# A change to a kernel

A Trainium2 kernel in raw Bass. Each change is traced through the code before it is run; then its result is given, and at the end why.

## The inputs

From the reference program:

~~~python
D_MODEL = 1024
BATCH = 1
SEQ = 512
DEPTH = 2
DEC_BATCH = 8
DEC_SEQ = 4
PAST_LEN = 2048
PAGE_SIZE = 128
N_A_LAYERS = DEPTH // 2
N_B_LAYERS = DEPTH - N_A_LAYERS
A_INNER = 2 * D_MODEL
A_HEADS = 4
A_HEAD_DIM = A_INNER // A_HEADS
A_QK_BLOCK = 4
CONV_W = 4
A_CHUNK = 64
A_PROJ_W = 4 * A_INNER + 2 * A_HEADS
B_HEADS = 16
B_KV_HEADS = 4
B_HEAD_DIM = D_MODEL // B_HEADS
B_GROUP = B_HEADS // B_KV_HEADS
B_WIDTH = B_HEADS * B_HEAD_DIM
N_BRANCH = 3
B_PROJ_W = 2 * B_WIDTH + N_BRANCH * B_HEADS
KV_PROJ_W = N_BRANCH * 2 * B_KV_HEADS * B_HEAD_DIM
ROPE_DIM = B_HEAD_DIM // 4
ROPE_THETA = 500000.0
CMP_LEN = 32
CMP_STRIDE = 16
CMP_HID = 2 * B_HEAD_DIM
SEL_BLOCK = 64
SEL_TOPN = 16
WINDOW = 512
Q_BLOCK = 128
FORCE_BONUS = 1e3
RMS_EPS = 1e-6
NEG = -1e30
kernel_name = "yoco_mlstm_nsa_decoder_step"
~~~

The reference program's inputs, by name, type and shape:

~~~text
x_prompt: float32 [1, 512, 1024]
x_sample: float32 [8, 4, 1024]
cache_kv_cmp: float32 [160, 128, 2, 4, 64]
cache_kv_sel: float32 [160, 128, 2, 4, 64]
cache_kv_win: float32 [8, 512, 2, 4, 64]
state_C: float32 [1, 8, 4, 512, 512]
state_n: float32 [1, 8, 4, 512]
state_m: float32 [1, 8, 4]
state_conv: float32 [1, 8, 3, 2048]
page_table: int32 [8, 16]
c_prompt: float32 [1, 1024]
c_sample: float32 [8, 1024]
a_norm_g: float32 [1, 1024]
a_ada_w: float32 [1, 1024, 3072]
a_ada_b: float32 [1, 3072]
a_w_in: float32 [1, 1024, 8200]
a_gate_b: float32 [1, 2, 4]
a_conv_w: float32 [1, 4, 2048]
a_conv_b: float32 [1, 2048]
a_wq: float32 [1, 512, 4, 4]
a_wk: float32 [1, 512, 4, 4]
a_hnorm_g: float32 [1, 4, 512]
a_skip: float32 [1, 2048]
a_w_out: float32 [1, 2048, 1024]
kv_norm_g: float32 [1024]
kv_ada_w: float32 [1024, 2048]
kv_ada_b: float32 [2048]
w_kv: float32 [1024, 1536]
kv_knorm_g: float32 [3, 64]
cmp_w1: float32 [2, 32, 64, 128]
cmp_b1: float32 [2, 128]
cmp_w2: float32 [2, 128, 64]
b_norm_g: float32 [1, 1024]
b_ada_w: float32 [1, 1024, 3072]
b_ada_b: float32 [1, 3072]
b_w_in: float32 [1, 1024, 2096]
b_qnorm_g: float32 [1, 64]
b_w_out: float32 [1, 1024, 1024]
~~~

## The kernel

This version passes the check below. Parts that the changes do not touch are left out, as marked.

~~~python
from contextlib import ExitStack
import concourse.bass as bass
import numpy as np
from concourse import mybir
from concourse.alu_op_type import AluOpType as ALU
F32 = mybir.dt.float32
I32 = mybir.dt.int32
ACT = mybir.ActivationFunctionType
AX = mybir.AxisListType
P = 128
D = 1024
KD = D // P
# ... lines 13 to 16 left out
TT = TP // P
AI, AH, AD = 2048, 4, 512
CW = 4
KH = AD // P
# ... lines 21 to 42 left out
def constants():
# ... lines 44 to 68 left out
    one9 = np.zeros((P, NS + 1)); one9[:, 0] = 1
# ... lines 70 to 94 left out
    both = np.arange(P)
# ... lines 96 to 109 left out
    at, cols = {}, 0
    order = [n for n in parts if n not in early] + list(early)
    for name in order:
        at[name] = (cols, parts[name][1])
        cols += parts[name][0].shape[1]
    return np.concatenate([parts[n][0] for n in order], 1), at, at[early[0]][0]
def allocator(nc, ctx, phase=""):
    def sb(name, shape, dt=F32):
        return ctx.enter_context(nc.sbuf_tensor(phase + name, list(shape), dt))
    def ps(name, shape):
        return ctx.enter_context(nc.psum_tensor(phase + name, list(shape), F32))
# ... lines 121 to 126 left out
    def sem(name):
        if not held:
            ctx.callback(give_back)
        held.append(nc.alloc_semaphore(phase + name))
        return held[-1]
    return sb, ps, sem
def hold(eng, sem, value, passed):
    eng.wait_ge(sem, value)
    eng.sem_inc(passed, 1)
def flat(ap, letters):
    return ap.rearrange(" ".join(letters) + " -> " + letters[0] + " (" + " ".join(letters[1:]) + ")")
def phase_inputs(nc, I, S):
    with ExitStack() as ctx:
        sb, ps, sem = allocator(nc, ctx, "start_")
# ... lines 141 to 158 left out
        bank = ps("bank", [P, 8, 512])
        (s_const, s_c, s_vec, s_x, s_conv, s_gw, s_n0, s_m0) = [sem(n) for n in (
            "const_in", "c_in", "vec_in", "x_in", "conv_in", "gate_in", "n0_in", "m0_in")]
        ada_in = [sem("ada_in0"), sem("ada_in1")]
        vec_t, vec_ok, c_tr, c_ok = sem("vec_transposed"), sem("vec_copied"), sem("c_transposed"), sem("c_copied")
        x_tr, x_ok = sem("x_transposed"), sem("x_copied")
        ada_mm, ada_cp, ada_tr, ada_ok = sem("ada_products"), sem("ada_copied"), sem("ada_transposed"), sem("ada_taken")
        pe_passed = sem("pe_passed")
        cv_tr, cv_ok = sem("conv_transposed"), sem("conv_copied")
        sq_ok, sum_ok, std_ok, rstd_ok = sem("squared"), sem("sums"), sem("std"), sem("rstd_ok")
        xn_ok, h_ok, hs_ok = sem("x_normed"), sem("h_prompt"), sem("h_sample")
        g_mm, g_li, g_abs, g_ln, g_rows, g_exp = [sem(n) for n in (
            "gate_products", "gate_raw", "gate_abs", "gate_log", "gate_rows", "gate_exp")]
        col_tr, col_ok, mb_mm, mb_ok, mb_exp = [sem(n) for n in (
            "columns_transposed", "columns_copied", "max_spread", "max_copied", "old_weights")]
        out_m, spill, next_in = sem("m_out"), sem("x_spilled"), sem("next_in")
        C = S.C
# ... lines 176 to 179 left out
        def _(sp):
# ... lines 181 to 197 left out
            for name, pairs in (("a_ada_w", 3), ("kv_ada_w", 2), ("b_ada_w", 3)):
                w = I[name] if len(I[name].shape) == 2 else I[name].rearrange("o k n -> (o k) n")
                w = w.rearrange("(k p) n -> p k n", p=P)
                with sp.Fori(0, pairs) as i:
                    for s in range(2):
                        sp.wait_ge(ada_mm, (i + done) * 2 + s + 1)
                        sp.dma_start(ada_w[:, s, :, :], w[:, :, bass.ds(i * 1024 + s * 512, 512)]).then_inc(
# ... lines 205 to 209 left out
            for s, region in ((0, 0), (1, 1)):
                sp.wait_ge(ada_mm, 2 + 15 + s)
                sp.dma_start(ada_w[:, s, :, :], w_next[:, :, region * AI:region * AI + AD]).then_inc(next_in, 16)
# ... lines 213 to 225 left out
        def _(pe):
            pe.sem_inc(ada_mm, 2)
# ... lines 228 to 313 left out
        def _(act):
# ... lines 315 to 321 left out
            act.dma_start(S.n0[1:, :], I["state_n"].rearrange("o n h d -> (o n) (h d)")).then_inc(s_n0, 16)
            act.sem_inc(ada_cp, 2)
# ... lines 324 to 358 left out
        def _(dve):
            dve.sem_inc(ada_ok, 2)
            dve.sem_inc(ada_tr, 2)
# ... lines 362 to 380 left out
            def ada(first, end, norms):
                with dve.Fori(first, end) as i:
                    for s in range(2):
                        dve.wait_ge(ada_tr, i * 2 + s + 3)
                        dve.tensor_tensor(S.ada[:, bass.ds(i * 8 + 4 * s, 4), :],
                                          bank[:, 4 + s, 0:36].rearrange("p (m n) -> p m n", m=4),
                                          bc(S.vec[:, bass.ds(i * 8 + 4 * s, 4)], 2, 9), ALU.add).then_inc(ada_ok, 1)
# ... lines 388 to 397 left out
            dve.tensor_tensor(hs, hs, bc(S.ada[:, 0:8, 1:], 3, TS_), ALU.add).then_inc(hs_ok, 1)
            ada(3, 5, ((1, 32, 72),))
            dve.wait_ge(g_mm, 1)
            for g, b, r in ((0, 2, LI), (1, 6, LF)):
                dve.tensor_scalar(rows[:, r, 0:TP], bank[0:AH, b, :], gate_b[:, g:g + 1], None, ALU.add)
                last = dve.tensor_scalar(rows[:, r, TP:T], bank[0:AH, 3, SS * (g + 1):SS * (g + 2)], gate_b[:, g:g + 1], None,
                                         ALU.add)
# ... lines 405 to 408 left out
            dve.tensor_tensor_scan(rows[:, B, :], C("keep"), rows[:, LF, :], 0.0, ALU.mult, ALU.add)
# ... lines 410 to 418 left out
            dve.tensor_tensor_scan(m_ext[:, 0:T], C("cut"), rows[:, V, :], -BIG, ALU.add, ALU.max)
            dve.tensor_copy(m_ext[:, T:], m0[:, 1:])
            dve.drain()
            dve.tensor_tensor(rows[:, LN, :], m_ext[:, 0:T], rows[:, B, :], ALU.add)
# ... lines 423 to 435 left out
            dve.tensor_copy(S.w_old9[:, :], bank[0:9, 7, 64:64 + AH])
# ... lines 437 to 447 left out
def phase_mlstm(nc, I, S):
    with ExitStack() as ctx:
        sb, ps, sem = allocator(nc, ctx, "mlstm_")
# ... lines 451 to 457 left out
        v = sb("v", [P, TT, AD]); vs = sb("vs", [P, AD])
        og = sb("og", [P, TT, AD]); ogs = sb("ogs", [SS, AD])
        kw = sb("kw", [P, TT, AD]); kwd = sb("kwd", [P, P])
# ... lines 461 to 463 left out
        cring = sb("cring", [P, 3, KH, AD])
        cg = sb("cg", [P, KH, 27])
        cur = sb("cur", [P, 3, 5]); curv = sb("curv", [P, 7, KH]); cur_old = sb("cur_old", [P, NS])
        den = sb("den", [P, 5]); ssum = sb("ssum", [P, 5]); junk = sb("junk", [P, AD])
        xs_e = sb("xs_e", [SS, SS]); st_s = sb("st_s", [SS, SS])
        bank = ps("bank", [P, 8, 512])
# ... lines 470 to 473 left out
        strips = flat(kt[:, :, :], "pkt")[:, 0:AD]
        o_strips = flat(acc[:, :, :], "pkx")[:, 0:AD]
        names = """sts_ok xc_mm xc_ok hist_ok acc_ok xconv_ok v_mm v_ok conv_tr convst_ok cg_ok
            z_mm z_ok o_mm o_ok bd_ok q_mm q_ok qks_mm qs_ok k_mm k_ok kw_mm kw_ok s_mm st_ok
            ss_mm decay_arg decay_ok den_mm num_mm num_ok cp_mm cp_ok n_mm n_ok kwn_ok outer_mm c_new nums_mm strips_ok vs_mm vs_ok os_mm os_ok
            total_mm hx_ok sum_ok hn_ok hns_ok hn_tr hn_used hns_tr hns_used act_ok""".split()
        E = {n: sem(n) for n in names}
        w_in = [sem("w_in0"), sem("w_in1")]
        c_in = [sem(f"c_in{i}") for i in range(3)]
        c_out, c_free, conv_free, act_free = [sem(n) for n in ("c_out", "c_free", "conv_free", "act_free")]
        outs, conv_out, act_out, next_in, rep_in = [sem(n) for n in ("small_out", "conv_out", "act_out", "next_in", "rep_in")]
        pool_passed, pe_passed = sem("pool_passed"), sem("pe_passed")
        convst = sb("convst", [27, AD])
        C = S.C
        PAIR = 2 * KH
        RING = NS + 1
        LOADS = [[n for n in range(NS) if n % 3 == s] for s in range(3)]
        big = ([(E["xc_ok"], 4, i) for i in range(4)] + [(E["v_ok"], 5, i) for i in range(4)]
# ... lines 492 to 506 stand in the diff
        w_dram = I["a_w_in"][0].rearrange("(k p) n -> p k n", p=P)
        c_dram = I["state_C"].rearrange("o n h (k p) e -> p (o n h) k e", p=P)
        cs_dram = I["o_Cs"].rearrange("o n h (k p) e -> p (o n h) k e", p=P)
        cp_dram = I["o_Cp"].rearrange("o n h (k p) e -> p (o n h) k e", p=P)
        @block.sync
        def _(sp):
# ... lines 513 to 515 left out
            for slot in w_in:
                sp.sem_inc(slot, 16)
            def load(h, slot, region, busy, count):
                sp.wait_ge(busy, count)
                sp.dma_start(win[:, slot, :, :], w_dram[:, :, bass.ds(h * AD + region * AI, AD)]).then_inc(w_in[slot], 16)
            def of_head(h):
                load(h, 0, 3, E["xc_mm"], h * 4 + 4)
                load(h, 1, 2, E["v_mm"], h * 5 + 5)
                for n in range(NS):
                    sp.wait_ge(c_free, h * RING + n + 1)
                    sp.dma_start(cring[:, n % 3, :, :], c_dram[:, bass.ds(h + n * AH, 1), :, :].rearrange(
                        "p a k e -> p (a k) e")).then_inc(c_in[n % 3], 16)
            with sp.Fori(0, AH - 1) as h:
                of_head(h)
                load(h + 1, 0, 0, E["z_mm"], h * PAIR + PAIR)
                load(h + 1, 1, 1, E["o_mm"], h * 5 + 5)
            of_head(AH - 1)
            wo = I["a_w_out"][0].rearrange("(k p) n -> p k n", p=P)
            for slot, (busy, n) in enumerate(((E["z_mm"], PAIR), (E["o_mm"], 5))):
                sp.wait_ge(busy, AH * n)
                sp.dma_start(S.stage[:, slot * KD * 512:(slot + 1) * KD * 512].rearrange("p (k n) -> p k n", k=16),
                             wo[:, :, slot * 256:(slot + 1) * 256]).then_inc(next_in, 16)
            sp.wait_ge(next_in, 32)
            sp.wait_ge(rep_in, 16 * (KH - 1))
            sp.wait_ge(E["n_ok"], AH + 1)
            sp.dma_start(I["o_np"].rearrange("o n h d -> (o n) (h d)"), S.n0[0:1, :]).then_inc(outs, 16)
            sp.dma_start(I["o_ns"].rearrange("o n h d -> (o n) (h d)"), S.n0[1:, :]).then_inc(outs, 16)
            sp.wait_ge(outs, 32)
        @block.gpsimd
        def _(pool):
            pool.sem_inc(c_free, 3)
            pool.sem_inc(conv_free, 1)
            pool.sem_inc(act_free, 1)
            with pool.Fori(0, AH) as h:
                hold(pool, E["sts_ok"], h + 1, pool_passed)
                hist = xpad[:, :, XW:].rearrange("p k (n x) -> p k n x", n=NS)
                c0 = S.conv0[:, bass.ds(h * (KH * 24), KH * 24)].rearrange("p (k n j) -> p k n j", k=KH, n=NS)
# ... lines 553 to 560 left out
                pool.dma_start(I["o_convp"][0, 0, :, bass.ds(h * AD, AD)], convst[0:3, :]).then_inc(conv_out, 16)
                pool.dma_start(I["o_convs"].rearrange("o n j c -> (o n j) c")[:, bass.ds(h * AD, AD)],
# ... lines 563 to 565 left out
                for n in range(NS):
                    if n > 1:
                        hold(pool, E["outer_mm"], h * 32 + 4 * (n - 1), pool_passed)
                    pool.tensor_scalar(kwn[:, n % 2, :], kwd[:, :], C("seq_of")[:, n:n + 1], None, ALU.mult).then_inc(
# ... lines 570 to 572 left out
                    if n > 0:
                        hold(pool, E["c_new"], h * 32 + 4 * n, pool_passed)
                        pool.dma_start(cs_dram[:, bass.ds(h + (n - 1) * AH, 1), :, :].rearrange("p a k e -> p (a k) e"),
# ... lines 576 to 578 left out
                pool.dma_start(cs_dram[:, bass.ds(h + (NS - 1) * AH, 1), :, :].rearrange("p a k e -> p (a k) e"),
                               cring[:, (NS - 1) % 3, :, :]).then_inc(c_out, 16)
                hold(pool, c_out, h * (16 * RING) + 16 * NS, c_free)
                hold(pool, E["cp_ok"], h * 4 + 4, pool_passed)
                pool.dma_start(cp_dram[:, bass.ds(h, 1), :, :].rearrange("p a k e -> p (a k) e"),
                               cring[:, NS % 3, :, :]).then_inc(c_out, 16)
                hold(pool, E["act_ok"], h + 1, pool_passed)
                pool.dma_start(S.act_scratch[:, bass.ds(h * KH, KH), :], szt[:, :, :]).then_inc(act_out, 16)
                hold(pool, c_out, h * (16 * RING) + 16 * RING, c_free)
                hold(pool, act_out, h * 16 + 16, act_free)
        @block.tensor
        def _(pe):
            ident = C("ident")
            with pe.Fori(0, AH) as h:
                def take_big(kind, i=0):
                    p = AT[kind] + i
                    if p >= 4:
                        s, n, at = big[p - 4]
                        pe.wait_ge(s, h * n + at + 1)
                    else:
                        pe.wait_ge(E["hn_used"], h * 4 + p + 1)
                    return bank[:, p % 4, :]
                def take_small(kind, i=0):
                    p = SMALL[kind] + i
                    if p >= 2:
                        s, n, at = small[p - 2]
                        pe.wait_ge(s, h * n + at + 1)
                    else:
                        pe.wait_ge(E["n_ok"] if p == 0 else E["hns_used"], h + 1)
                    return bank[:, 4 + p % 2, :]
                pe.wait_ge(w_in[0], h * 32 + 16)
                for i in range(KH):
                    for o, at in ((take_big("xc", i), 0), (take_small("xc", i), HALF)):
                        for k in range(KD):
                            last = pe.matmul(o[:, 0:HALF], win[:, 0, k, i * P:(i + 1) * P], S.h[:, k, at:at + HALF],
                                             start=(k == 0), stop=(k == KD - 1))
# ... lines 615 to 621 left out
                pe.wait_ge(w_in[1], h * 32 + 16)
                sample_strips(take_small("vs"), 1, E["vs_mm"])
# ... lines 624 to 629 left out
                pe.matmul(take_small("vfold"), C("fold4"), strips, start=True, stop=True).then_inc(E["v_mm"], 1)
                pe.wait_ge(E["cg_ok"], h + 1)
                o = take_small("conv")
# ... lines 633 to 637 left out
                o_s = take_small("qks")
# ... lines 639 to 643 left out
                for j, (kind, mm) in enumerate((("q", E["q_mm"]), ("k", E["k_mm"]))):
                    for i in range(KH):
                        o = take_big(kind, i)
                        pe.matmul(o, bd[:, j, i, :], xconv[:, i, 0:TP], start=True, stop=True).then_inc(mm, 1)
                o = take_small("kwd")
# ... lines 649 to 651 left out
                for a in range(TT):
                    o = take_big("kw", a)
# ... lines 654 to 657 left out
                def gate_z(j):
                    i, half = j // 2, j % 2
                    o = take_small("z", j)
# ... lines 661 to 664 left out
                def gate_o(i):
                    o = take_small("o", i)
# ... lines 667 to 673 left out
                def state(n):
                    pe.wait_ge(c_in[n % 3], h * 16 * len(LOADS[n % 3]) + 16 * (LOADS[n % 3].index(n) + 1))
                    if n == 0:
                        pe.wait_ge(E["qs_ok"], h + 1)
                    for k in range(KH):
                        last = pe.matmul(bank[k * SS:(k + 1) * SS, 6, :], qn[:, k, n * SS:(n + 1) * SS], cring[:, n % 3, k, :],
                                         start=(n == 0), stop=(n == NS - 1), skip_group_check=True)
                    last.then_inc(E["nums_mm"], 1)
                    pe.wait_ge(E["kwn_ok"], h * 8 + n + 1)
                    if n == 0:
                        pe.wait_ge(E["v_ok"], h * 5 + 5)
                    for k in range(KH):
                        o = take_big("outer", n * KH + k)
                        pe.matmul(o, kwn[k * SS:(k + 1) * SS, n % 2, :], vs[k * SS:(k + 1) * SS, :], start=True,
                                  stop=True).then_inc(E["outer_mm"], 1)
                pe.wait_ge(w_in[0], h * 32 + 32)
                for j in range(PAIR):
                    gate_z(j)
                    if j % 2 == 1:
                        state(j // 2)
                pe.wait_ge(w_in[1], h * 32 + 32)
                sample_strips(take_small("os"), 1, E["os_mm"])
                for i in range(TT):
                    gate_o(i)
                    state(TT + i)
# ... lines 699 to 701 left out
                o = take_small("ss")
# ... lines 703 to 711 left out
                hold(pe, E["sts_ok"], h + 2, pe_passed)
# ... lines 713 to 726 left out
                for a in range(TT):
                    o = take_big("num", a)
                    for s in range(a + 1):
                        w = st[:, XE[s] + (a - s) * P:XE[s] + (a - s + 1) * P]
# ... lines 731 to 748 stand in the diff
                    for a in range(TT):
                        last = pe.transpose(o[:, a * P:(a + 1) * P], og[:, a, i * P:(i + 1) * P], ident)
                    last.then_inc(E["hn_tr"], 1)
                o = take_small("hns")
                hold(pe, E["hns_ok"], h + 1, pe_passed)
# ... lines 754 to 759 stand in the diff
                act.wait_ge(E["sts_ok"], h + 1)
                for i in range(KH):
                    act.wait_ge(E["xc_mm"], h * 4 + i + 1)
                    second = bank[:, b_small("xc", i), 0:HALF]
                    act.copy(xpad[:, i, CW - 1:CW - 1 + HALF], bank[:, b_big("xc", i), 0:HALF])
# ... lines 765 to 769 left out
                act.copy(strips, bank[:, b_small("vs"), :]).then_inc(E["vs_ok"], 1)
# ... lines 771 to 779 left out
                act.copy(convst[:, :], bank[0:27, b_small("conv"), :]).then_inc(E["convst_ok"], 1)
# ... lines 781 to 783 left out
                for i in range(KH):
                    act.wait_ge(E["k_mm"], h * 4 + i + 1)
                    act.mul(kt[:, i, 0:TP], bank[:, b_big("k", i), :], AD ** -0.5).then_inc(E["k_ok"], 1)
# ... lines 787 to 790 left out
                for j in range(PAIR):
                    act.wait_ge(E["z_mm"], h * PAIR + j + 1)
                    at = j % 2 * HALF
                    act.activation(szt[:, j // 2, at:at + HALF], bank[:, b_small("z", j), 0:HALF], ACT.Silu).then_inc(E["z_ok"], 1)
                act.wait_ge(E["os_mm"], h + 1)
                act.copy(o_strips, bank[:, b_small("os"), :]).then_inc(E["os_ok"], 1)
                for i in range(TT + 1):
                    act.wait_ge(E["o_mm"], h * 5 + i + 1)
                    o = bank[:, b_small("o", i), :]
                    if i < TT:
                        act.activation(og[:, i, :], o, ACT.Sigmoid).then_inc(E["o_ok"], 1)
                    else:
                        act.activation(ogs[:, :], o[0:SS, :], ACT.Sigmoid).then_inc(E["o_ok"], 1)
# ... lines 804 to 808 left out
                act.activation(ssum[0:SS, TT:TT + 1], ssum[0:SS, TT:TT + 1], ACT.Sqrt, scale=1.0 / AD,
# ... lines 810 to 814 left out
                act.activation(ssum[:, 0:TT], ssum[:, 0:TT], ACT.Sqrt, scale=1.0 / AD, bias=C("eps")[:, 0:1]).then_inc(
                    E["sum_ok"], 1)
                act.wait_ge(c_free, h * RING + RING)
                for i in range(KH):
                    act.wait_ge(E["cp_mm"], h * 4 + i + 1)
                    act.copy(cring[:, NS % 3, i, :], bank[:, b_big("cp", i), :]).then_inc(E["cp_ok"], 1)
        @block.vector
        def _(dve):
            dve.memset(qn[:, :, :], 0.0)
            dve.drain()
            dve.sem_inc(E["sts_ok"], 1)
            dve.sem_inc(E["n_ok"], 1)
            dve.sem_inc(E["hns_used"], 1)
            dve.sem_inc(E["hn_used"], 4)
            with dve.Fori(0, AH) as h:
                dve.tensor_copy(cur[:, :, 0:TT], S.cols[:, bass.ds(h, 1), :, 0:TT].rearrange("p o j a -> p (o j) a"))
                dve.tensor_copy(cur[0:SS, :, TT:TT + 1], S.cols[0:SS, bass.ds(h, 1), :, TT:TT + 1].rearrange(
                    "p o j a -> p (o j) a"))
                dve.tensor_copy(cur_old[:, :], S.w_old[:, bass.ds(h, 1), :].rearrange("p o n -> p (o n)"))
                dve.tensor_copy(curv[:, :, :], S.vec[:, 88:200].rearrange("p (r k) -> p r k", k=16)[:, :, bass.ds(h * KH, KH)])
                for j in range(2):
                    dve.tensor_tensor(bd[:, j].rearrange("p k (g c) -> p k g c", c=4),
                                      bc(S.wq[:, j, bass.ds(h * KH, KH), :], 2, 32),
# ... lines 838 to 842 left out
                for j in range(CW):
                    for i in range(KH):
                        if j == 0:
                            dve.tensor_scalar(acc[:, i, 0:w], xpad[:, i, 0:w], curv[:, 0, i:i + 1], None, ALU.mult)
                        else:
                            dve.scalar_tensor_tensor(acc[:, i, 0:w], xpad[:, i, j:j + w], curv[:, j, i:i + 1],
                                                     acc[:, i, 0:w], ALU.mult, ALU.add)
# ... lines 850 to 855 left out
                dve.tensor_copy(vs[:, :], bank[:, b_small("vfold"), :]).then_inc(E["v_ok"], 1)
                dve.wait_ge(E["cg_ok"], h + 1)
                for s in range(TT):
                    dve.tensor_scalar(xe[:, XE[s]:XE[s] + TP - s * P], S.mb[:, bass.ds(h, 1), s * P:TP].rearrange("p o t -> p (o t)"),
                                      cur[:, 0, s:s + 1], 0.0, ALU.subtract, ALU.max)
                dve.tensor_scalar(xs_e[:, :], S.mb[0:SS, bass.ds(h, 1), TP:T].rearrange("p o t -> p (o t)"), cur[0:SS, 0, TT:TT + 1], 0.0,
# ... lines 862 to 864 left out
                o = bank[:, b_small("qks"), 0:KH * SS].rearrange("p (k s) -> p k s", k=KH)
                dve.tensor_copy(qt[:, :, TP:T], o)
                dve.tensor_scalar(kt[:, :, TP:T], bank[:, b_small("qks"), KH * SS:2 * KH * SS].rearrange("p (k s) -> p k s", k=KH),
                                  AD ** -0.5, None, ALU.mult)
                o4 = o.rearrange("p k (n t) -> p k n t", n=NS)
                qd = qn[:, :, :].rearrange("p k (n x) -> p k n x", n=NS)[:, :, :, 0:TS_]
                for k in range(KH):
                    dve.tensor_tensor(qd[:, k], o4[:, k], S.w_inter[:, bass.ds(h, 1), :].rearrange(
# ... lines 873 to 875 left out
                n0h = S.n0t[:, bass.ds(h * (KH * 9), KH * 9)].rearrange("p (k n) -> p k n", k=KH)[:, :, 1:9]
# ... lines 877 to 880 left out
                dve.tensor_copy(cur[:, 1, TT:TT + 1], S.cols[:, bass.ds(h, 1), 1, TT:TT + 1].rearrange("p o a -> p (o a)"))
                dve.drain()
                dve.wait_ge(E["kw_mm"], h * 5 + 1)
                dve.tensor_scalar(kwd[:, :], bank[:, b_small("kwd"), 0:P], AD ** -0.5, cur[:, 1, TT:TT + 1], ALU.mult,
                                  ALU.mult).then_inc(E["kw_ok"], 1)
                for i in range(TT):
                    dve.wait_ge(E["kw_mm"], h * 5 + i + 2)
                    dve.tensor_scalar(kw[:, i, :], bank[:, b_big("kw", i), :], AD ** -0.5, cur[:, 1, i:i + 1], ALU.mult,
# ... lines 889 to 894 left out
                for n in range(NS):
                    for k in range(KH):
                        dve.wait_ge(E["outer_mm"], h * 32 + n * KH + k + 1)
                        c = cring[:, n % 3, k, :]
                        dve.scalar_tensor_tensor(c, c, cur_old[:, n:n + 1], bank[:, b_big("outer", n * KH + k), :],
                                                 ALU.mult, ALU.add).then_inc(E["c_new"], 1)
                dve.wait_ge(E["ss_mm"], h + 1)
                dve.tensor_tensor(st_s[:, :], bank[0:SS, b_small("ss"), 0:SS], xs_e[:, :], ALU.mult)
# ... lines 903 to 907 left out
                dve.drain().then_inc(E["sts_ok"], 1)
# ... lines 909 to 927 left out
                for a in range(TT):
                    dve.wait_ge(E["num_mm"], h * 4 + a + 1)
                    dve.scalar_tensor_tensor(og[:, a, :], bank[:, b_big("num", a), :], den[:, a:a + 1], og[:, a, :],
# ... lines 931 to 937 left out
                    dve.tensor_scalar(xconv[:, i, :], xconv[:, i, :], curv[:, 6, i:i + 1], None, ALU.mult)
                dve.wait_ge(E["sum_ok"], h * 2 + 2)
                dve.reciprocal(ssum[:, 0:TT], ssum[:, 0:TT])
                dve.drain()
# ... lines 942 to 953 stand in the diff
                                             xconv[:, i, 0:TP], ALU.mult, ALU.add).then_inc(E["hn_used"], 1)
                dve.wait_ge(E["hns_tr"], h + 1)
                for i in range(KH):
                    last = dve.scalar_tensor_tensor(xconv[:, i, TP:T], bank[:, b_small("hns"), i * SS:(i + 1) * SS],
                                                    curv[:, 5, i:i + 1], xconv[:, i, TP:T], ALU.mult, ALU.add)
# ... lines 959 to 964 stand in the diff
    dve.tensor_tensor(t, x, x, ALU.mult)
    dve.drain()
    s = ss[0:rows, 0:tiles * heads]
    dve.tensor_reduce(s, t.rearrange("p a h d -> p (a h) d"), AX.X, ALU.add)
# ... lines 969 to 987 left out
    dve.tensor_tensor(x2, parts[2], parts[3], ALU.add)
    dve.drain()
def phase_project(nc, I, S):
    with ExitStack() as ctx:
        sb, ps, sem = allocator(nc, ctx, "proj_")
# ... lines 993 to 995 left out
        at = KD * T + (TT + 1) * BW
# ... lines 997 to 1002 left out
        ss = sb("ss", [P, 5 * 8])
        rstd = sb("rstd", [P, T])
        norm_g = sb("norm_g", [P, 4, BD])
        strips = sb("strips", [P, 512])
# ... lines 1007 to 1013 stand in the diff
        C = S.C
        chunks = [("kv", b) for b in range(3)] + [("q", b) for b in range(2)] + [("z", b) for b in range(2)]
        items = ([(E["kv_ok"], b * 5 + a + 1) for b in range(3) for a in range(TT)]
                 + [(E["q_ok"], b * 5 + a + 1) for b in range(2) for a in range(TT)] + [(E["z_ok"], i + 1) for i in range(8)]
                 + [(E["g_ok"], i + 1) for i in range(5)])
        n_before = {"kv": 0, "q": 12, "z": 20, "g": 28}
        trs = ([("k", br, pr) for br in (1, 2) for pr in range(2)] + [("ks",)] + [("q", hp) for hp in range(8)] + [("qs",)])
        block = ctx.enter_context(nc.Block())
        def bank_of(kind, i):
            return bank[:, (n_before[kind] + i) % 4, :]
        @block.sync
        def _(sp):
            wo = I["a_w_out"][0].rearrange("(k p) n -> p k n", p=P)
            slot_k16 = [wring[:, s, :].rearrange("p (k n) -> p k n", k=16) for s in range(2)]
# ... lines 1028 to 1030 left out
            sp.dma_start(S.x1[:, :, :], S.x_scratch).then_inc(E["x_in"], 16)
            for slot in w_in:
                sp.sem_inc(slot, 16)
            sp.dma_start(flat(norm_g[:, 0:3, :], "pad"), I["kv_knorm_g"].rearrange("a d -> (a d)").partition_broadcast(P)).then_inc(
                E["small_in"], 16)
# ... lines 1036 to 1044 stand in the diff
                    ("q", 1): (E["q_mm"], 10)}
            for c, (kind, b) in enumerate(chunks):
                if c < 2:
                    sp.wait_ge(E["wo_mm"], 4 + 2 * (c + 1))
                else:
                    sp.wait_ge(*done[chunks[c - 2]])
                if kind != "z":
                    src = (w_kv if kind == "kv" else w_b)[:, :, b * 512:(b + 1) * 512]
                    sp.dma_start(slot_k8[c % 2], src).then_inc(w_in[c % 2], 16)
                else:
                    for g in range(G):
                        for h in range(2):
                            src = w_b[:, :, bass.ds(BW + b * 512 + (h * G + g) * BD, BD)]
                            sp.dma_start(slot_k8[c % 2][:, :, bass.ds((g * 2 + h) * BD, BD)], src).then_inc(w_in[c % 2], 16)
            sp.dma_start(I["o_win_s"][:, 0:WIN - TS_].rearrange("n r c h d -> n (r c h d)"),
                         I["cache_kv_win"][:, TS_:].rearrange("n r c h d -> n (r c h d)")).then_inc(E["win_copy"], 16)
# ... lines 1061 to 1089 left out
            sp.wait_ge(E["win_copy"], 16)
            sp.wait_ge(E["rows_in"], 16 * 2 * BKV)
        @block.gpsimd
        def _(pool):
            pool.memset(S.kv[:, TT, :, :], 0.0).then_inc(E["zero_ok"], 1)
# ... lines 1095 to 1097 left out
            pool.memset(qn[:, TT, :], 0.0).then_inc(E["zero_ok"], 1)
        @block.tensor
        def _(pe):
            ident = C("ident")
            for s in range(2):
                pe.wait_ge(w_in[s], 16)
            for k in range(16):
                if k % KH == 0:
                    pe.wait_ge(act_parts[k // KH], 16)
                for b in range(4):
# ... lines 1108 to 1122 stand in the diff
            pe.wait_ge(E["x_new"], 8)
            for k in range(KD):
                pe.wait_ge(E["sq_ok"], k + 1)
                for half in range(2):
                    last = pe.matmul(bank[:, 4 + half, 0:HALF], C("ones"), xn[:, k, half * HALF:(half + 1) * HALF],
                                     start=(k == 0), stop=(k == KD - 1))
            last.then_inc(E["sums"], 1)
            def take(kind, i):
                p = n_before[kind] + i
                if p >= 4:
# ... lines 1133 to 1139 stand in the diff
                    pe.wait_ge(E["h_bs_ok"], 1)
                h = h_kv if kind == "kv" else h_b
                if kind != "z":
                    mm = E["kv_mm"] if kind == "kv" else E["q_mm"]
                    for a in range(TT):
                        o = take(kind, b * TT + a)
# ... lines 1146 to 1150 left out
                        if a == 1:
                            if c == 0:
                                pe.wait_ge(E["h_kvs_ok"], 1)
                            else:
                                pe.wait_ge(E["strip_ok"], c)
# ... lines 1156 to 1159 left out
                            last.then_inc(E["strip_mm"], 1)
                    pe.wait_ge(E["strip_ok"], c + 1)
# ... lines 1162 to 1184 left out
            for j, it in enumerate(trs):
# ... lines 1186 to 1195 left out
                elif it[0] == "ks":
# ... lines 1197 to 1200 left out
                elif it[0] == "q":
# ... lines 1202 to 1208 left out
        def _(act):
# ... lines 1210 to 1227 left out
            def strip_out(c):
                act.wait_ge(E["strip_mm"], c + 1)
                if c > 0:
                    act.wait_ge(E["kv_mm"] if c <= 3 else E["q_mm"], 5 * c if c <= 3 else 5 * (c - 3))
                act.copy(strips[:, :], bank[:, 6, :]).then_inc(E["strip_ok"], 1)
            for c in range(3):
                strip_out(c)
            for n in range(2):
                act.wait_ge(E["k_sum"], n + 1)
                act.activation(ss[:, 0:20], ss[:, 0:20], ACT.Sqrt, scale=1.0 / BD, bias=C("eps")[:, 0:1]).then_inc(
                    E["k_root"], 1)
            act.wait_ge(E["zero_ok"], 2)
# ... lines 1240 to 1247 left out
            def q_root(n):
                act.wait_ge(E["q_sum"], n + 1)
                act.activation(ss[:, 0:40], ss[:, 0:40], ACT.Sqrt, scale=1.0 / BD, bias=C("eps")[:, 0:1]).then_inc(
# ... lines 1251 to 1275 left out
        def _(dve):
            dve.wait_ge(E["x_in"], 16)
            with dve.Fori(0, 2) as i:
                for b in range(4):
                    dve.wait_ge(E["wo_mm"], i * 4 + b + 1)
# ... lines 1281 to 1290 left out
                    dve.tensor_tensor(x, x, t, ALU.add).then_inc(E["x_new"], 1)
# ... lines 1292 to 1297 left out
            for j, (h, sh, ok) in enumerate(((h_kv, 24, E["h_kvs_ok"]), (h_b, 40, E["h_bs_ok"]))):
# ... lines 1299 to 1302 left out
                dve.tensor_tensor(hs, hs, bc(S.ada[:, sh:sh + 8, 1:], 3, TS_), ALU.add).then_inc(ok, 1)
            dve.wait_ge(E["zero_ok"], 1)
# ... lines 1305 to 1321 left out
def compress_pe(pe, E, it, M, piece, xt, hid, w1, w2, kcv, bank, ident, weights_in=0, between=None):
    for c in range(2):
# ... lines 1324 to 1340 left out
        if weights_in and c == 0:
            pe.wait_ge(E["w_in"], weights_in)
# ... lines 1343 to 1356 left out
def compress_act(act, E, it, M, xt, hid, b1, ss, bank, eps, between=None):
# ... lines 1358 to 1373 left out
    act.activation(ss[0:M - 1, 0:BKV], ss[0:M - 1, 0:BKV], ACT.Sqrt, scale=1.0 / BD, bias=eps[0:M - 1, 0:1]).then_inc(
        E["kc_root"], 1)
def compress_dve(dve, E, it, M, xt, kcv, ss, tmp, g, C, bank, between=None, last_piece=None):
# ... lines 1377 to 1400 left out
def load_blocks(pool, I, blk, name, out, loaded):
    src = I[name].rearrange("g (m p) c h d -> (g m) (p c h d)", p=CST)
    pool.indirect_dma_start(out, None, src, bass.IndirectOffsetOnAxis(ap=blk[:, 0:1], axis=0)).then_inc(loaded, 16)
def phase_prompt(nc, I, S):
    with ExitStack() as ctx:
        sb, ps, sem = allocator(nc, ctx, "prompt_")
# ... lines 1407 to 1417 left out
        ss = sb("ss", [P, 8])
# ... lines 1419 to 1426 left out
        bank = ps("bank", [P, 8, 512])
        names = (COMPRESS_SEMS + """ rows_in page_in w_in kct_tr kct_ok vcr_in vcr_zero sc_mm max_ok exp_ok p_ok tr pt_a pt_d
            pv_mm o_ok b1_in b1_tr c_arg c_exp c_ok coef_ok spill""").split()
        E = {n: sem(n) for n in names}
        C = S.C
# ... lines 1432 to 1449 left out
        def _(sp):
            sp.dma_start(b1r[:, :], I["cmp_b1"]).then_inc(E["b1_in"], 16)
            for c in range(2):
                sp.dma_start(S.w1[:, c], I["cmp_w1"][c].rearrange("(k q) d e -> (q d) k e", q=2)).then_inc(E["w_in"], 16)
                sp.dma_start(S.w2[:, c], I["cmp_w2"][c]).then_inc(E["w_in"], 16)
            sp.dma_start(S.kg0[:, :], I["kv_knorm_g"][0].partition_broadcast(P)).then_inc(E["w_in"], 16)
# ... lines 1456 to 1493 left out
        def _(pe):
# ... lines 1495 to 1543 left out
            def values(u):
# ... lines 1545 to 1547 left out
                if g == "c":
                    pe.sem_inc(E["pv_mm"], 1)
# ... lines 1550 to 1552 left out
                if first and m >= 2:
                    pe.wait_ge(E["o_ok"], m - 1)
# ... lines 1555 to 1577 left out
        def _(act):
# ... lines 1579 to 1607 left out
            for u in range(N + 4):
# ... lines 1609 to 1616 left out
                if u - 4 in last_of_pair:
                    pr, g = last_of_pair[u - 4]
                    act.wait_ge(E["pv_mm"], u - 3)
                    act.copy(S.ot[:, pr * G + g, 0:TP], bank[:, o_bank(pr, g), :]).then_inc(E["o_ok"], 1)
# ... lines 1621 to 1715 left out
def phase_sample(nc, I, S):
    with ExitStack() as ctx:
        sb, ps, sem = allocator(nc, ctx, "sample_")
        M = PAST // CST
        R = BH * TS_
# ... lines 1721 to 1735 left out
        at = 0
# ... lines 1737 to 1761 left out
        ss = sb("ss", [P, 8])
        bank = ps("bank", [P, 8, 512])
# ... lines 1764 to 1766 left out
        E = {n: sem(n) for n in names}
        C = S.C
# ... lines 1769 to 1774 left out
        last = Fills(BACK_KEYS + BACK_P, *last_at)
# ... lines 1776 to 1790 left out
        def _(sp):
            win_src = I["cache_kv_win"].rearrange("n (a p) c h d -> n p a (c h d)", p=P)
            sp.dma_start(winr[:, :, :], win_src[0:1].rearrange("o p a c -> p (o a) c")).then_inc(E["win_in"], 16)
            with sp.Fori(1, NS) as n:
                sp.wait_ge(E["pv_mm"], n)
                sp.dma_start(winr[:, :, :], win_src[bass.ds(n, 1)].rearrange("o p a c -> p (o a) c")).then_inc(E["win_in"], 16)
# ... lines 1797 to 2083 left out
        def _(dve):
# ... lines 2085 to 2097 left out
            def attend(seg, n, with_next):
# ... lines 2099 to 2115 left out
                dve.tensor_tensor(s[:, HW:HW + SS], bank[:, 10 % 3, HW + SS:HW + 2 * SS], hidden, ALU.add).then_inc(E["out_d"], 1)
# ... lines 2117 to 2132 left out
                dve.tensor_tensor(imp[:, :], bank[:, 4, 0:NSEL], C("forced"), ALU.add).then_inc(E["top_in"], 1)
# ... lines 2134 to 2190 left out
                dve.tensor_reduce(o_all[:, bass.ds(n, 1), :].rearrange("p o d -> p (o d)"),
                                  acc[:, :, :, :].rearrange("p b h d -> p d (b h)"), AX.X, ALU.add).then_inc(E["o2_ok"], 1)
# ... lines 2193 to 2203 left out
def phase_output(nc, I, S):
    with ExitStack() as ctx:
        sb, ps, sem = allocator(nc, ctx, "out_")
# ... lines 2207 to 2209 left out
        bank = ps("bank", [P, 8, 512])
        names = "x_in prod mm x_new tr y_ok outs".split()
        E = {n: sem(n) for n in names}
        C = S.C
# ... lines 2214 to 2283 left out
        S = Shared()
        S.const, S.n_late = sb("const", [P, n_late]), n_late
        def C(name):
            at, shape = const_at[name]
            w = int(np.prod(shape[1:]))
            table, at = (S.const, at) if at < n_late else (S.const1, at - n_late)
            ap = table[0:shape[0], at:at + w]
            if len(shape) == 3:
                ap = ap.rearrange("p (a b) -> p a b", a=shape[1])
            return ap
        S.C = C
        S.x_scratch = nc.dram_tensor("x_scratch", (P, KD, T), F32, kind="Internal").ap()
        S.act_scratch = nc.dram_tensor("act_scratch", (P, AI // P, T), F32, kind="Internal").ap()
        S.g_scratch = nc.dram_tensor("g_scratch", (SS, 3 * BH), F32, kind="Internal").ap()
        S.g_rows = nc.dram_tensor("g_rows", (P // 2, NS, 3), F32, kind="Internal").ap()
        S.stage = sb("stage", [P, 2 * KD * 512])
        S.blocks = sb("blocks", [P, NS], I32)
        S.blk = sb("blk", [P, 1], I32)
        S.vec = sb("vec", [P, 200])
        S.ada = sb("ada", [P, 64, NS + 1])
        S.gs = sb("gs", [P, 3, KD, NS + 1])
# ... lines 2305 to 2309 left out
            S.n0 = sb("n0", [NS + 1, AI]); S.n0t = sb("n0t", [P, 144])
            S.mb = sb("mb", [P, AH, T]); S.m0b = sb("m0b", [P, AH, NS])
            S.w_inter = sb("w_inter", [P, AH, SS]); S.w_old = sb("w_old", [P, AH, NS])
            S.w_old9 = sb("w_old9", [NS + 1, AH]); S.w_cur = sb("w_cur", [NS + 1, 1])
# ... lines 2314 to 2319 left out
        S.x1 = sb("x1", [P, KD, T])
        S.sz = sb("sz", [P, KD, T])
        S.qs = sb("qs", [P, 2, G, SS])
        S.kts = sb("kts", [P, 2, 2, SS])
        S.area = sb("area", [P, 3 * KD, T])
        area = flat(S.area[:, :, :], "pkt")
        S.ot = S.area[:, 0:KD, :]
        n_w1 = 2 * 16 * P
        S.w1 = area[:, KD * T:KD * T + n_w1].rearrange("p (c k e) -> p c k e", c=2, k=16)
        S.spare = area[:, KD * T + n_w1:]
        S.grow = sb("grow", [P, NS, 3])
        S.g_dup = [S.g_rows.rearrange("(h t) n b -> h t n b", t=TS_)[:, t] for t in range(TS_)]
        S.kvs = sb("kvs", [SS, 3 * 2 * BKV * BD])
        S.kg0 = sb("kg0", [P, BD])
        S.b1 = sb("b1", [P, 2]); S.w2 = sb("w2", [P, 2, BD])
# ... lines 2335 to 2348 left out
    arrays, I = {}, {}
# ... lines 2350 to 2352 left out
        I[name] = nc.dram_tensor(f"in_{name}", a.shape, mybir.dt.from_np(a.dtype), kind="ExternalInput").ap()
    table, at, n_late = constants()
# ... lines 2355 to 2357 left out
        I[name] = nc.dram_tensor(name, shape, F32, kind="ExternalOutput").ap()
# ... lines 2359 to 2361 left out
~~~

## The check

Each version is built for the chip and then run in the instruction-level simulator with its race detector on. The run must end, and the outputs must be finite and agree with the reference within bounds. A version can fail by a data race, a semaphore race, a deadlock, NaN or inf, wrong values, a read of memory that it has not written, or a refusal by the build. The simulator fills memory that was never written with NaN and refuses most reads of bytes that still belong to an earlier tile.

## Change 1, to the kernel above

~~~diff
--- before.py
+++ after.py
@@ -492,15 +492,16 @@
                + [(E["q_ok"], 4, i) for i in range(4)] + [(E["k_ok"], 4, i) for i in range(4)]
                + [(E["kw_ok"], 5, 1 + i) for i in range(4)] + [(E["c_new"], 32, i) for i in range(32)]
                + [(E["st_ok"], 4, i) for i in range(4)] + [(E["num_ok"], 4, i) for i in range(4)]
-               + [(E["cp_ok"], 4, i) for i in range(4)] + [(E["hn_used"], 4, i) for i in range(4)])
-        AT = {"xc": 0, "v": 4, "q": 8, "k": 12, "kw": 16, "outer": 20, "s": 52, "num": 56, "cp": 60, "hn": 64}
+               + [(E["cp_ok"], 4, 0), (E["cp_ok"], 4, 1)] + [(E["hn_used"], 4, i) for i in range(4)]
+               + [(E["cp_ok"], 4, 2), (E["cp_ok"], 4, 3)])
+        AT = {"xc": 0, "v": 4, "q": 8, "k": 12, "kw": 16, "outer": 20, "s": 52, "num": 56, "cp": 60, "hn": 62}
         small = ([(E["xc_ok"], 4, i) for i in range(4)] + [(E["vs_ok"], 1, 0), (E["v_ok"], 5, 4), (E["convst_ok"], 1, 0), (E["qs_ok"], 1, 0),
                  (E["kw_ok"], 5, 0)] + [(E["z_ok"], PAIR, i) for i in range(PAIR)] + [(E["os_ok"], 1, 0)]
-                 + [(E["o_ok"], 5, i) for i in range(5)] + [(E["sts_ok"], 1, 1), (E["n_ok"], 1, 1), (E["hns_used"], 1, 1)])
+                 + [(E["o_ok"], 5, i) for i in range(5)] + [(E["sts_ok"], 1, 1), (E["hns_used"], 1, 1), (E["n_ok"], 1, 1)])
         SMALL = {"xc": 0, "vs": 4, "vfold": 5, "conv": 6, "qks": 7, "kwd": 8, "z": 9, "os": 9 + PAIR, "o": 10 + PAIR,
-                 "ss": 15 + PAIR, "n": 16 + PAIR, "hns": 17 + PAIR}
+                 "ss": 15 + PAIR, "hns": 16 + PAIR, "n": 17 + PAIR}
         def b_big(kind, i=0):
-            return (AT[kind] + i) % 4
+            return (AT[kind] + i + (4 if kind == "cp" and i >= 2 else 0)) % 4
         def b_small(kind, i=0):
             return 4 + (SMALL[kind] + i) % 2
         block = ctx.enter_context(nc.Block())
@@ -731,18 +732,13 @@
                         last = pe.matmul(o, w, v[:, s, :], start=(s == 0), stop=(s == a))
                     last.then_inc(E["num_mm"], 1)
                 pe.wait_ge(E["kw_ok"], h * 5 + 5)
-                for i in range(KH):
+                def state(i):
                     o = take_big("cp", i)
                     for a in range(TT):
                         last = pe.matmul(o, kw[:, a, i * P:(i + 1) * P], v[:, a, :], start=(a == 0), stop=(a == TT - 1))
                     last.then_inc(E["cp_mm"], 1)
-                o = take_small("n")
-                for a in range(TT):
-                    pe.matmul(o[0:9, :], C("one9"), kw[:, a, :], start=(a == 0), stop=False)
-                for k in range(KH):
-                    last = pe.matmul(o[0:9, k * P:(k + 1) * P], C("seq_of9")[:, k, :], kwd[:, :], start=False,
-                                     stop=(k == KH - 1))
-                last.then_inc(E["n_mm"], 1)
+                state(0)
+                state(1)
                 pe.wait_ge(E["hn_ok"], h + 1)
                 for i in range(KH):
                     o = take_big("hn", i)
@@ -754,6 +750,15 @@
                 for i in range(KH):
                     last = pe.transpose(o[:, i * SS:(i + 1) * SS], ogs[:, i * P:(i + 1) * P], ident[0:SS, 0:SS])
                 last.then_inc(E["hns_tr"], 1)
+                state(2)
+                state(3)
+                o = take_small("n")
+                for a in range(TT):
+                    pe.matmul(o[0:9, :], C("one9"), kw[:, a, :], start=(a == 0), stop=False)
+                for k in range(KH):
+                    last = pe.matmul(o[0:9, k * P:(k + 1) * P], C("seq_of9")[:, k, :], kwd[:, :], start=False,
+                                     stop=(k == KH - 1))
+                last.then_inc(E["n_mm"], 1)
         @block.scalar
         def _(act):
             with act.Fori(0, AH) as h:
@@ -942,12 +947,6 @@
                 for a in range(TT):
                     dve.tensor_scalar(og[:, a, :], og[:, a, :], ssum[:, a:a + 1], None, ALU.mult)
                 dve.drain().then_inc(E["hn_ok"], 1)
-                dve.wait_ge(E["n_mm"], h + 1)
-                n_h = S.n0[:, bass.ds(h * AD, AD)]
-                dve.tensor_copy(S.w_cur[:, :], S.w_old9[:, bass.ds(h, 1)])
-                dve.drain()
-                dve.scalar_tensor_tensor(n_h, n_h, S.w_cur[:, 0:1], bank[0:9, b_small("n"), :], ALU.mult,
-                                         ALU.add).then_inc(E["n_ok"], 1)
                 for i in range(KH):
                     dve.wait_ge(E["hn_tr"], h * 4 + i + 1)
                     dve.scalar_tensor_tensor(xconv[:, i, 0:TP], bank[:, b_big("hn", i), :], curv[:, 5, i:i + 1],
@@ -959,6 +958,12 @@
                 last.then_inc(E["hns_used"], 1)
                 dve.drain()
                 dve.tensor_tensor(szt[:, :, :], xconv[:, :, :], szt[:, :, :], ALU.mult).then_inc(E["act_ok"], 1)
+                dve.wait_ge(E["n_mm"], h + 1)
+                n_h = S.n0[:, bass.ds(h * AD, AD)]
+                dve.tensor_copy(S.w_cur[:, :], S.w_old9[:, bass.ds(h, 1)])
+                dve.drain()
+                dve.scalar_tensor_tensor(n_h, n_h, S.w_cur[:, 0:1], bank[0:9, b_small("n"), :], ALU.mult,
+                                         ALU.add).then_inc(E["n_ok"], 1)
 def norm_rope(dve, x, heads, tmp, ss, g, cos, sin, summed, rooted, n):
     rows, tiles = x.shape[0], x.shape[1]
     t = tmp[0:rows, 0:tiles * heads * BD].rearrange("p (a h d) -> p a h d", a=tiles, h=heads)
@@ -1007,7 +1012,7 @@
         bank = ps("bank", [P, 8, 512])
         names = """x_in rows_in small_in wo_mm x_new sq_ok sums std_ok xn_ok h_kv_ok h_kvs_ok h_b_ok h_bs_ok kv_mm kv_ok q_mm
             q_ok z_mm z_ok g_mm g_ok k_sum k_root k_done q_sum q_root q_done tr tr_ok outs g_out g_back
-            win_copy zero_ok strip_mm strip_ok""".split()
+            win_copy zero_ok strip_mm strip_ok wo_head""".split()
         E = {n: sem(n) for n in names}
         w_in = [sem("w_in0"), sem("w_in1")]
         act_parts = [sem(f"act_in{i}") for i in range(4)]
@@ -1036,9 +1041,11 @@
             sp.dma_start(norm_g[:, 3, :], I["b_qnorm_g"].rearrange("a d -> (a d)").partition_broadcast(P)).then_inc(
                 E["small_in"], 16)
             sp.dma_start(gw[:, :, :], I["b_w_in"][0, :, 2 * BW:].rearrange("(k p) g -> p k g", p=P)).then_inc(E["small_in"], 16)
-            for s in range(2):
-                sp.wait_ge(E["wo_mm"], 2 * (s + 1))
-                sp.dma_start(slot_k16[s], wo[:, :, 512 + s * 256:768 + s * 256]).then_inc(w_in[s], 16)
+            for k in range(4):
+                sp.wait_ge(E["wo_head"], k + 1)
+                for s in range(2):
+                    sp.dma_start(slot_k16[s][:, k * KH:(k + 1) * KH, :],
+                                 wo[:, k * KH:(k + 1) * KH, 512 + s * 256:768 + s * 256]).then_inc(w_in[s], 16)
             w_kv = I["w_kv"].rearrange("(k p) n -> p k n", p=P)
             w_b = I["b_w_in"][0].rearrange("(k p) n -> p k n", p=P)
             done = {("kv", 0): (E["kv_mm"], 5), ("kv", 1): (E["kv_mm"], 10), ("kv", 2): (E["kv_mm"], 15), ("q", 0): (E["q_mm"], 5),
@@ -1108,15 +1115,20 @@
                     w = wring[:, b // 2, k * 256 + b % 2 * P:k * 256 + (b % 2 + 1) * P]
                     for o, at in ((bank[:, b, :], 0), (bank[:, 4 + b, :], HALF)):
                         last = pe.matmul(o[:, 0:HALF], w, act_in[:, k, at:at + HALF], start=(k == 0), stop=(k == 15))
-                    if k == 15:
+                    if k == 15 and b < 3:
                         last.then_inc(E["wo_mm"], 1)
+                    elif k == 15:
+                        last.then_inc(E["wo_mm"], 1)
+                if k % KH == KH - 1:
+                    pe.sem_inc(E["wo_head"], 1)
             for s in range(2):
-                pe.wait_ge(w_in[s], 32)
                 for j in range(2):
                     b = 2 * s + j
                     pe.wait_ge(E["x_new"], b + 1)
                     for o, at in ((bank[:, b, :], 0), (bank[:, 4 + b, :], HALF)):
                         for k in range(16):
+                            if j == 0 and at == 0 and k % KH == 0:
+                                pe.wait_ge(w_in[s], 32 + 16 * (k // KH))
                             w = wring[:, s, k * 256 + j * P:k * 256 + (j + 1) * P]
                             last = pe.matmul(o[:, 0:HALF], w, act_in[:, k, at:at + HALF], start=(k == 0), stop=(k == 15))
                     last.then_inc(E["wo_mm"], 1)
@@ -1133,7 +1145,7 @@
                     pe.wait_ge(*items[p - 4])
                 return bank_of(kind, i)
             for c, (kind, b) in enumerate(chunks):
-                pe.wait_ge(w_in[c % 2], 32 + 16 * (c // 2 + 1) + (112 if kind == "z" else 0))
+                pe.wait_ge(w_in[c % 2], 80 + 16 * (c // 2 + 1) + (112 if kind == "z" else 0))
                 w = wring[:, c % 2, :].rearrange("p (k n) -> p k n", k=KD)
                 if c == 3:
                     pe.wait_ge(E["h_b_ok"], 1)
~~~

### Trace

1. Hunks in order.
- 492: the `big` order becomes cp0, cp1, hn0-3, cp2, cp3; `AT["hn"]` goes from 64 to 62; `small` and `SMALL` swap n and hns; `b_big` adds 4 for cp with i >= 2. Touches PSUM banks 0-5.
- 731/754 (PE): the cp products become `state(i)`; 0 and 1 run before hn, 2 and 3 after hns, then n.
- 942/959 (DVE): the n update moves to the end of the head.
- 1007: new semaphore `wo_head`.
- 1036 (SP): the two second-half `wo` loads become eight quarter loads, gated by `wo_head`.
- 1108 (PE): `pe.sem_inc(E["wo_head"], 1)` after each quarter; graded waits on `w_in[s]`.
- 1133: the `w_in` base goes from 32 to 80.

2. The big ring. `take_big` is printed and not in the diff: `p = AT[kind] + i`, wait on `big[p - 4]` if p >= 4, return `bank[:, p % 4, :]`. Entry counts: xc 0-3, v 4-7, q 8-11, k 12-15, kw 16-19, c_new 20-51, st 52-55, num 56-59, then cp_ok #0 and #1 at 60 and 61, hn_used #0-3 at 62-65, cp_ok #2 and #3 at 66 and 67.
- cp0: p=60, bank 0, waits big[56] = num_ok, h*4+1.
- cp1: p=61, bank 1, waits big[57] = num_ok, h*4+2.
- hn0: p=62, bank 2, waits big[58] = num_ok, h*4+3.
- hn1: p=63, bank 3, waits big[59] = num_ok, h*4+4.
- hn2: p=64, bank 0, waits big[60] = cp_ok, h*4+1.
- hn3: p=65, bank 1, waits big[61] = cp_ok, h*4+2.
These six agree with their neighbours.

3. Does `state(2)` get position 66? The list was laid out for that, and `b_big` adds 4. But `take_big("cp", 2)` computes p = 60 + 2 = 62, since the correction of 4 is only in `b_big`. It waits on big[58] = num_ok >= h*4+3, already met before hn0. The bank is 62 % 4 = 2; `b_big` gives (60+2+4) % 4 = 2, so the reader on ACT looks in the right bank. The missing piece is the wait: position 66 would have used big[62] = hn_used, h*4+1. Likewise cp3 takes p=63, bank 3, and waits on num_ok instead of hn_used, h*4+2.

4. Who still uses bank 2 then? hn0 was transposed into it, and DVE reads it with `dve.scalar_tensor_tensor(xconv[:, i, 0:TP], bank[:, b_big("hn", i), :], ...)`, incrementing hn_used. For i=0, b_big is 62 % 4 = 2; for i=1 it is 3. So PE writes cp2 into bank 2 with `start` on its first matmul while the DVE read may be pending.

5. Does another wait order them? Between hn0 and `state(2)` PE meets: hn2 and hn3 on cp_ok (ACT copies); `take_small("hns")`; `hold(pe, E["hns_ok"], h + 1, pe_passed)`; the hns transposes. For hns, p = 24 and small[22] is o_ok #4, an ACT sigmoid. ACT's cp copies follow c_free and cp_mm, neither of which carries hn_used.
The increment of `hns_ok` stands in left-out lines. However, every printed DVE line from `dve.drain().then_inc(E["hn_ok"], 1)` to the end of the head is visible apart from nothing relevant: hn_tr loop, `dve.wait_ge(E["hns_tr"], h + 1)`, hns loop, act_ok, n. None raises hns_ok, and hns_tr itself needs hns_ok, so its increment precedes the hn_tr loop. It cannot cover the hn0 read.

6. Trip h=0 by hand: hn_used starts at 4. DVE waits hn_tr >= 1, reads bank 2, hn_used becomes 5. PE, after hn_tr reaches 4 and hns_tr 1, issues cp2 with num_ok already 4. Nothing between hn_tr 1 and cp2 needs hn_used 5. Middle and last heads repeat it. The Trainium skill's PSUM page says a TensorE write and a VectorE access of one bank and quadrant together is a collision, and that hardware does not arbitrate. This is an unordered pair on every head.

7. Small ring: hns p=24, bank 4; n p=25, bank 5, waits small[23] = sts_ok, h+2. Does next-head xc0 in bank 4 wait for hns? It waits `n_ok >= h + 1`; n_ok now comes after hns_used on DVE, so the wait covers it. xc1 in bank 5 waits hns_used only, yet PE has already passed the n_ok wait at xc0. Closed by that order.

8. Next-head big banks: xc0 in bank 0 nominally waits hn_used h*4+1 though hn2 was there; the same n_ok wait, in the tuple built before any matmul, covers all four hn reads. xc2 in bank 2 follows cp2, read by ACT: `take_small("xc", 2)` waits xc_ok h*4+1, where xc_ok's increment is left out, though its consumer copies `act.copy(xpad...)` run on ACT after the cp copies. No failure is claimed there.

9. Deadlock? DVE's last `wait_ge(E["n_mm"], h + 1)` needs PE's n, which needs sts_ok and cp2/cp3 on num_ok; all precede it. The next head's xc0 needs n_ok from that DVE line. No cycle. The second `def state(i)` replaces the first only after its last call in the body. `n_ok` ends at AH+1, as SP waits.

10. Projection counts: w_in starts at 16 by `sp.sem_inc(slot, 16)` on the other sequence's side, and the old wait of 32 for one load agrees with a base of 16 before it. Four quarters end at 80, and the next chunk waits 96 = 80 + 16. The totals agree.

11. Is the graded wait sound? The four quarters for slot s share `w_in[s]`, and SP waits only on wo_head between them. The DMA page states that two DMAs in flight on one semaphore can fill each other's count, so 32, 48 and 64 do not name a particular quarter. A semaphore race is possible here.

12. Is `pe.sem_inc(E["wo_head"], 1)` a completion signal? It is a separate instruction after the matmuls. The PSUM page says a sequencer increment can fire while a matmul is in flight; the old code hung the increment on the matmul. SP may then overwrite `slot_k16[s]` rows still being read. This is another unordered pair, in a later phase.

13. Weighing: the certain fault met first is in the mLSTM phase, head 0: cp2 into bank 2 against the DVE read of hn0, with no semaphore between. The projection faults of steps 11 and 12 come later. Forecast: a data race on PSUM.

Verdict before the run: it fails with a data race (chance of passing: 3 in 100).

### Result

The version failed with a data race.

~~~text
PsumBankConflict: PSUM bank conflict (core 0): PE WRITE(mlstm_bank) and the earlier DVE READ(mlstm_bank) both use PSUM bank 2, partitions 0-31, and nothing orders them: the earlier instruction is DVE instruction #184 and engine PE is only synchronized with DVE instructions through #183.
Prior Instruction I-2502 : DVE TensorScalarPtr wait:S[mlstm_hn_tr]>=R[DVE_tmp_2438] out=[dt.float32@mlstm_xconv_set:[[2176, 128], [1, 512]]] in=[dt.float32@mlstm_bank_set+1024:[[4096, 128], [1, 512]], dt.float32@mlstm_curv_set+20:[[28, 128], [1, 1]], dt.float32@mlstm_xconv_set:[[2176, 128], [1, 512]]] op0=AluOpType.mult reverse0=False op1=AluOpType.add reverse1=False apply_transpose=False is_tensor_scalar_addr=False is_scalar_tensor_tensor=True is_tensor_tensor_scan=False negate_second_output=False  update:S[mlstm_hn_used]++1
Current Instruction I-1908 :  PE Matmult wait:S[mlstm_num_ok]>=R[PE_tmp_1312] out=[dt.float32@mlstm_bank_set+1024:[[4096, 128], [1, 512]]] in=[dt.float32@mlstm_v_set:[[2048, 128], [1, 512]], dt.float32@mlstm_kw_set+256:[[2048, 128], [1, 128]]] start_tensor_calc=True stop_tensor_calc=False tile_size=(128, 128) tile_position=(0, 0) 
~~~

## Trying a fix

Steps 3 and 4 found it: PE I-1908 is cp2, whose `num_ok` wait leaves DVE #184 (I-2502, reading hn0 from `mlstm_bank` bank 2) unordered. Position 66 alone is insufficient: `hn_used` starts at 4, so its entries need `4 + i`. Steps 11 and 12 need mending too.

~~~diff
--- before.py
+++ after.py
@@ -493,5 +493,5 @@
                + [(E["kw_ok"], 5, 1 + i) for i in range(4)] + [(E["c_new"], 32, i) for i in range(32)]
                + [(E["st_ok"], 4, i) for i in range(4)] + [(E["num_ok"], 4, i) for i in range(4)]
-               + [(E["cp_ok"], 4, 0), (E["cp_ok"], 4, 1)] + [(E["hn_used"], 4, i) for i in range(4)]
+               + [(E["cp_ok"], 4, 0), (E["cp_ok"], 4, 1)] + [(E["hn_used"], 4, 4 + i) for i in range(4)]
                + [(E["cp_ok"], 4, 2), (E["cp_ok"], 4, 3)])
         AT = {"xc": 0, "v": 4, "q": 8, "k": 12, "kw": 16, "outer": 20, "s": 52, "num": 56, "cp": 60, "hn": 62}
@@ -593,10 +593,13 @@
             with pe.Fori(0, AH) as h:
                 def take_big(kind, i=0):
-                    p = AT[kind] + i
+                    p = AT[kind] + i + (4 if kind == "cp" and i >= 2 else 0)
                     if p >= 4:
                         s, n, at = big[p - 4]
                         pe.wait_ge(s, h * n + at + 1)
                     else:
-                        pe.wait_ge(E["hn_used"], h * 4 + p + 1)
+                        if p < 2:
+                            pe.wait_ge(E["hn_used"], h * 4 + p + 3)
+                        else:
+                            pe.wait_ge(E["cp_ok"], h * 4)
                     return bank[:, p % 4, :]
                 def take_small(kind, i=0):
@@ -1043,6 +1046,10 @@
             sp.dma_start(gw[:, :, :], I["b_w_in"][0, :, 2 * BW:].rearrange("(k p) g -> p k g", p=P)).then_inc(E["small_in"], 16)
             for k in range(4):
-                sp.wait_ge(E["wo_head"], k + 1)
+                if k < 3:
+                    sp.wait_ge(E["wo_head"], k + 1)
+                else:
+                    sp.wait_ge(E["wo_mm"], 4)
                 for s in range(2):
+                    sp.wait_ge(w_in[s], 16 + 16 * k)
                     sp.dma_start(slot_k16[s][:, k * KH:(k + 1) * KH, :],
                                  wo[:, k * KH:(k + 1) * KH, 512 + s * 256:768 + s * 256]).then_inc(w_in[s], 16)
@@ -1116,10 +1123,8 @@
                     for o, at in ((bank[:, b, :], 0), (bank[:, 4 + b, :], HALF)):
                         last = pe.matmul(o[:, 0:HALF], w, act_in[:, k, at:at + HALF], start=(k == 0), stop=(k == 15))
-                    if k == 15 and b < 3:
+                    if k == 15:
                         last.then_inc(E["wo_mm"], 1)
-                    elif k == 15:
-                        last.then_inc(E["wo_mm"], 1)
-                if k % KH == KH - 1:
-                    pe.sem_inc(E["wo_head"], 1)
+                    elif k % KH == KH - 1 and b == 3:
+                        last.then_inc(E["wo_head"], 1)
             for s in range(2):
                 for j in range(2):
~~~

Products cp2 and cp3 now wait for `hn_used` at h*4+5 and h*4+6, the reads of hn0 and hn1; the next head waits for the banks' real last readers. SP orders each slot's quarters, which makes the graded counts sound, and matmuls now carry `wo_head`. The totals stay at 80. New risks are the zero-count `cp_ok` wait at head 0 and SP blocking between quarters; no cycle shows in the printed lines. Left-out users of the moved banks weigh little. Chance of passing: 86 in 100.

The patched version passed the check.

The run confirms that the patched version passes as a whole; it was not run on a chip. No run tested the bank hunks and the projection hunks separately, so no run shows whether the projection hunks or the extra `cp_ok` wait were needed. The patch cures the race. It gives up overlap: `sp.wait_ge(w_in[s], 16 + 16 * k)` lets each slot's next quarter load start only once its previous quarter has landed. One semaphore per slot and quarter would keep that overlap.

## Why change 1 failed

The deciding rule is in the message and on the Trainium skill's PSUM page: accesses by two engines to one bank and quadrant must be ordered. The page says that the hardware does not arbitrate and that a colliding reader mostly gets wrong data, so results on a chip can be wrong too (not run).

Before the change all four cp products came ahead of the hn transposes. Each hn transpose waited for the `cp_ok` of its bank, and the next head's xc products waited for `hn_used`. No cp product followed an hn read within a head.

The trace in hindsight. Steps 3, 4 and 6 decided it, and hold in that. Step 3 is incomplete in "The missing piece is the wait": `big[62]` at h*4+1 is 1 in head 0, already met by the initial 4. Step 10 is unclear in "on the other sequence's side": `sp.sem_inc(slot, 16)` stands in the same phase's SP block; its sums 80 and 96 hold. Step 5 on `hns_ok` and step 8 on `xc_ok` touch left-out lines; step 5's inference from `hns_tr` is sound.

The run of change 1 stopped before it could show the projection faults of steps 11 and 12. The patched version has neither: SP waits for a slot's earlier quarters before it issues the next, so a later quarter's increments come after those that PE's wait counts, and the releases ride on matmuls.

To carry over. When a ring of PSUM banks is reordered, recompute the position in both the writer's and the reader's index function, and check that a wait found there for a read of the same loop trip is not already met by the semaphore's initial increments.
